# A change to a kernel

A Trainium2 kernel in Tile for eight cores. Each change is traced through the code before it is run; then its result is given, and at the end why.

## The inputs

From the reference program:

~~~python
D_MODEL = 1024
BATCH = 1
SEQ = 1024
DEPTH = 1
CHUNK = 64
CONV_DIM = 512
CONV_WIDTH = 31
SB_HEADS = 8
SB_HEAD_DIM = 64
SB_DIM = SB_HEADS * SB_HEAD_DIM
Q_BLOCK = 128
N_BRANCH = 2
PEER_HEADS = 8
PEER_KEY_DIM = 256
PEER_HALF = PEER_KEY_DIM // 2
N_KEYS = 128
N_EXPERTS = N_KEYS * N_KEYS
PEER_TOPK = 16
TOKEN_BLOCK = 128
LN_EPS = 1e-5
DEEPNORM_ALPHA = (2.0 * DEPTH) ** 0.25
DEEPNORM_BETA = (8.0 * DEPTH) ** -0.25
COL_CONV = 0
COL_Q = COL_CONV + 2 * CONV_DIM
COL_K = COL_Q + SB_DIM
COL_V = COL_K + SB_DIM
COL_GATE = COL_V + SB_DIM
IN_COLS = COL_GATE + N_BRANCH * D_MODEL
kernel_name = "hybrid_conv_stickbreak_peer_deepnorm"
_drawn_inputs = setup_float32
def setup_float32(seed: int = 0) -> dict:
    key = jax.random.key(0)
    ks = jax.random.split(key, 24)
    L, D = DEPTH, D_MODEL
    f32 = jnp.float32
    nrm = lambda k, shape, s: jax.random.normal(k, shape, f32) * s
    x = jax.random.normal(ks[0], (BATCH, SEQ, D), f32)
    w_in = nrm(ks[1], (L, D, IN_COLS), D ** -0.5)
    col_scale = jnp.ones((IN_COLS,), f32).at[COL_V:COL_GATE].set(DEEPNORM_BETA)
    w_in = w_in * col_scale
    b_in = nrm(ks[2], (L, IN_COLS), 0.02)
    conv_w_dw = nrm(ks[3], (L, CONV_WIDTH, CONV_DIM), CONV_WIDTH ** -0.5)
    conv_b_dw = nrm(ks[4], (L, CONV_DIM), 0.02)
    conv_ln_g = 1.0 + nrm(ks[5], (L, CONV_DIM), 0.02)
    conv_ln_b = nrm(ks[6], (L, CONV_DIM), 0.02)
    conv_w_pw2 = nrm(ks[7], (L, CONV_DIM, D), DEEPNORM_BETA * CONV_DIM ** -0.5)
    conv_b_pw2 = nrm(ks[8], (L, D), 0.02)
    sb_w_o = nrm(ks[9], (L, SB_DIM, D), DEEPNORM_BETA * SB_DIM ** -0.5)
    w_out = nrm(ks[10], (L, D, D), DEEPNORM_BETA * D ** -0.5)
    b_out = nrm(ks[11], (L, D), 0.02)
    ln1_g = 1.0 + nrm(ks[12], (L, D), 0.02)
    ln1_b = nrm(ks[13], (L, D), 0.02)
    peer_w_q = nrm(ks[14], (L, D, PEER_HEADS * PEER_KEY_DIM), D ** -0.5)
    peer_keys_1 = nrm(ks[15], (L, PEER_HEADS, N_KEYS, PEER_HALF), PEER_HALF ** -0.5)
    peer_keys_2 = nrm(ks[16], (L, PEER_HEADS, N_KEYS, PEER_HALF), PEER_HALF ** -0.5)
    peer_u = nrm(ks[17], (L, N_EXPERTS, D), D ** -0.5)
    peer_v = nrm(ks[18], (L, N_EXPERTS, D), DEEPNORM_BETA)
    ln2_g = 1.0 + nrm(ks[19], (L, D), 0.02)
    ln2_b = nrm(ks[20], (L, D), 0.02)
    return {"x": x, "w_in": w_in, "b_in": b_in,
            "conv_w_dw": conv_w_dw, "conv_b_dw": conv_b_dw,
            "conv_ln_g": conv_ln_g, "conv_ln_b": conv_ln_b,
            "conv_w_pw2": conv_w_pw2, "conv_b_pw2": conv_b_pw2,
            "sb_w_o": sb_w_o, "w_out": w_out, "b_out": b_out,
            "ln1_g": ln1_g, "ln1_b": ln1_b,
            "peer_w_q": peer_w_q, "peer_keys_1": peer_keys_1, "peer_keys_2": peer_keys_2,
            "peer_u": peer_u, "peer_v": peer_v,
            "ln2_g": ln2_g, "ln2_b": ln2_b}
def setup_float32(seed=0):
    import zlib
    import numpy as np
    out = dict(_drawn_inputs(seed))
    spreads = {}
    factors = {'b_in': 3.204,
     'conv_b_dw': 3.484,
     'conv_ln_g': 4.199,
     'conv_ln_b': 4.323,
     'conv_b_pw2': 2.834,
     'ln2_g': 2.836,
     'ln2_b': 2.949}
    for name, (base, spread) in spreads.items():
        noise = np.random.default_rng([zlib.crc32(name.encode()), seed]).standard_normal(out[name].shape)
        drawn = base * np.exp(spread * noise) if base else spread * noise
        out[name] = __import__('jax').numpy.asarray(drawn.astype(out[name].dtype))
    for name, factor in factors.items():
        out[name] = (out[name] * factor).astype(out[name].dtype)
    return out
def setup_inputs():
    return {k: jnp.asarray(v).astype(jnp.bfloat16) for k, v in setup_float32(0).items()}
~~~

## The kernel

This version passes the check below.

~~~python
import concourse.bass as bass
from concourse import mybir
from concourse.masks import make_identity
from concourse.kernels.custom_comms.mesh import (
    tile_mesh_allgather_device,
    tile_mesh_alltoall_device,
)
BF = mybir.dt.bfloat16
F32 = mybir.dt.float32
I32 = mybir.dt.int32
ALU = mybir.AluOpType
AF = mybir.ActivationFunctionType
GROUPS = [list(range(8))]
ALPHA = 2.0 ** 0.25
EPS = 1e-5
KB = 1024
CORES = ("core_a", "core_b", "hbm")
def input_shard_spec():
    return {
        "conv_w_dw": (None, None, CORES),
        "conv_b_dw": (None, CORES),
        "peer_u": (None, CORES, None),
        "peer_v": (None, CORES, None),
    }
def kernel(tc, ins, outs):
    nc = tc.nc
    out = outs[0]
    pid = nc.partition_id()
    x = ins["x"][0]
    w_in = ins["w_in"][0]
    arena = tc.alloc_tile_pool(name="arena", bufs=1)
    cst = tc.alloc_tile_pool(name="cst", bufs=1)
    pp = tc.alloc_tile_pool(name="pp", bufs=1, space=bass.MemoryType.PSUM)
    def at(shape, dt, off, name):
        return arena.tile(shape, dt, name=name, offset=off)
    def ps_g(name="pg"):
        return pp.tile([128, 512], F32, name=name, tag="g", bufs=2)
    def ps_o(name="po"):
        return pp.tile([128, 512], F32, name=name, tag="o", bufs=2)
    def ps_z(name="pz"):
        return pp.tile([128, 512], F32, name=name, tag="z", bufs=2)
    def ps_a(name):
        return pp.tile([128, 512], F32, name=name, tag="a", bufs=1)
    def ps_t(shape, name="pt", tag="t"):
        return pp.tile(shape, BF, name=name, tag=tag, bufs={"t": 1, "a": 1, "o": 2, "g": 2}[tag])
    class Region:
        def __init__(self, base, limit):
            self.off, self.limit, self.map = base, limit, {}
        def tile(self, shape, dt, name, bufs=1):
            if name not in self.map:
                n = mybir.dt.size(dt)
                for d in shape[1:]:
                    n *= d
                n = (n + 31) // 32 * 32
                self.map[name] = self.off
                self.off += n * bufs
                assert self.off <= self.limit, (name, self.off / KB)
            return arena.tile(shape, dt, name=name, tag=name, offset=self.map[name], bufs=bufs)
    RA = Region(120 * KB, 157 * KB)
    RT = Region(136 * KB, 157 * KB)
    RR = Region(136 * KB, 157 * KB)
    RP = Region(157 * KB, 165 * KB)
    RB = Region(165 * KB, 190 * KB)
    RS = Region(96 * KB, 120 * KB)
    UT = at([128, 8, 2048], BF, 0, "UT")
    for nm, n in (("fA1", 2048), ("fB1", 2048), ("fD1", 2048), ("h11", 2048)):
        RB.map[nm] = RB.off
        RB.off += n
    wgc = at([128, 8, 256], BF, RB.map["fA1"], "wgc")
    gsend = [at([128, 8, 2, 64], BF, RB.map[nm], f"gsend{c}") for c, nm in enumerate(("fD1", "h11"))]
    xsb = at([128, 8, 1024], BF, 32 * KB, "xsb")
    xT = at([128, 8, 1024], BF, 48 * KB, "xT")
    wout = at([128, 8, 1024], BF, 64 * KB, "wout")
    wpo = [at([128, 4, 1024], BF, (80 + 8 * b) * KB, f"wpo{b}") for b in range(2)]
    wc = RA.tile([128, 8, 320], BF, name="wc")
    xr = x.rearrange("(n p) d -> p n d", p=128)
    wr = w_in.rearrange("(k p) c -> p k c", p=128)
    for n in range(2):
        nc.sync.dma_start(out=xsb[:, n, :], in_=xr[:, n, :])
    for s in (2, 3):
        nc.sync.dma_start(out=wc[:, :, 64 * s:64 * s + 64], in_=wr[:, :, bass.ds(pid * 64 + 512 * s, 64)])
    for n in range(2, 4):
        nc.sync.dma_start(out=xsb[:, n, :], in_=xr[:, n, :])
    for s in (4, 0, 1):
        nc.sync.dma_start(out=wc[:, :, 64 * s:64 * s + 64], in_=wr[:, :, bass.ds(pid * 64 + 512 * s, 64)])
    nc.sync.dma_start(out=wgc[:], in_=wr[:, :, bass.ds(pid * 256 + 2560, 256)])
    rows = cst.tile([65, 2048], BF, name="rows")
    nc.vector.memset(rows[:], 0.0)
    for dup in range(2):
        nc.gpsimd.dma_start(out=rows[64:65, 320 + 64 * dup:384 + 64 * dup], in_=ins["conv_b_dw"][:, :])
    nc.gpsimd.dma_start(out=rows[64:65, 448:704], in_=ins["b_in"][:, bass.ds(pid * 256 + 2560, 256)])
    nc.gpsimd.dma_start(out=rows[32:33, 0:1024], in_=ins["conv_b_pw2"][:, :])
    RE = Region(148 * KB + 512, 157 * KB)
    borow = RE.tile([1, 1024], BF, name="borow")
    nc.gpsimd.dma_start(out=borow[:], in_=ins["b_out"][:, :])
    e0 = cst.tile([65, 128], BF, name="e0")
    e1 = cst.tile([65, 64], BF, name="e1")
    e12 = cst.tile([65, 64], BF, name="e12")
    e2 = cst.tile([65, 512], BF, name="e2")
    for e, ps in ((e0, (0,)), (e1, (32,)), (e12, (32, 64)), (e2, (64,))):
        nc.vector.memset(e[:], 0.0)
        for p_ in ps:
            nc.vector.memset(e[p_:p_ + 1, :], 1.0)
    vecs = cst.tile([64, 128], BF, name="vecs")
    nc.vector.memset(vecs[:], 0.0)
    nc.sync.dma_start(out=rows[64:65, 0:320].rearrange("o (s c) -> o s c", s=5), in_=ins["b_in"][:, 0:2560].rearrange("o (s c) -> o s c", s=5)[:, :, bass.ds(pid * 64, 64)])
    nc.sync.dma_start(out=vecs[0:8, :], in_=ins["ln1_g"][0].rearrange("(k p) -> k p", p=128))
    nc.sync.dma_start(out=vecs[8:16, :], in_=ins["ln1_b"][0].rearrange("(k p) -> k p", p=128))
    nc.sync.dma_start(out=vecs[16:24, 0:64], in_=ins["conv_ln_g"][0].rearrange("(k p) -> k p", p=64))
    nc.sync.dma_start(out=vecs[24:32, 0:64], in_=ins["conv_ln_b"][0].rearrange("(k p) -> k p", p=64))
    nc.sync.dma_start(out=vecs[32:63, 0:64], in_=ins["conv_w_dw"][0])
    for n in range(4, 8):
        nc.sync.dma_start(out=xsb[:, n, :], in_=xr[:, n, :])
    xo = at([128, 1024], BF, 96 * KB, "xo")
    for c in range(2):
        nc.sync.dma_start(out=xo[64 * c:64 * c + 64, :], in_=x[bass.ds(pid * 64 + 512 * c, 64), :])
    warm = cst.tile([128, 1], F32, name="warm")
    nc.gpsimd.memset(warm[:], 0.0)
    nc.scalar.activation(out=warm[:], in_=warm[:], func=AF.Sigmoid)
    bulk_dmas = []
    def bulk(dst, src):
        d = nc.sync.dma_start(out=dst, in_=src)
        bulk_dmas.append(d)
        if len(bulk_dmas) > 2:
            tc.add_manual_dep(
                d.ins, bulk_dmas[-3].ins.name,
                mybir.DependencyInfo(mybir.DependencyClass.Sync, mybir.DependencyReason.DATA), reason="bulk load pacing")
    def behind(inst, prev):
        tc.add_manual_dep(
            inst.ins, prev.ins.name,
            mybir.DependencyInfo(mybir.DependencyClass.NoSync, mybir.DependencyReason.DATA), reason="issue order")
    def load_proj_w():
        for br, src in ((1, ins["sb_w_o"][0]), (0, ins["conv_w_pw2"][0])):
            sr = src.rearrange("(k p) n -> p k n", p=128)
            for hf in range(2):
                bulk(wpo[br][:, 2 * hf:2 * hf + 2, :], sr[:, 2 * hf:2 * hf + 2, :])
        wor = ins["w_out"][0].rearrange("(k p) n -> p k n", p=128)
        for hf in range(4):
            bulk(wout[:, 2 * hf:2 * hf + 2, :], wor[:, 2 * hf:2 * hf + 2, :])
    def load_wq():
        sr = ins["peer_w_q"][0].rearrange("(k p) c -> p k c", p=128)
        for k in (3, 4, 5, 6, 7, 2, 0, 1):
            bulk(wq[k][:], sr[:, k])
    ur = ins["peer_u"][0].rearrange("(i p) d -> p i d", p=128)
    ident = cst.tile([128, 128], BF, name="ident")
    make_identity(nc, ident[:])
    maskneg = cst.tile([128, 128], BF, name="maskneg")
    nc.gpsimd.memset(maskneg[:], 0.0)
    nc.gpsimd.affine_select(out=maskneg[:], in_=maskneg[:], pattern=[[-1, 128]], compare_op=ALU.is_gt, fill=-1e30, base=0, channel_multiplier=1)
    iota_i = cst.tile([128, 128], I32, name="iota_i")
    nc.gpsimd.iota(iota_i[:], [[1, 128]], base=0, channel_multiplier=0)
    TCH = 8
    iota_r = cst.tile([128, 128, TCH], BF, name="iota_r")
    nc.gpsimd.iota(iota_r[:], [[1, 128], [0, TCH]], base=0, channel_multiplier=0, allow_small_or_imprecise_dtypes=True)
    ones_c = cst.tile([64, 64], BF, name="ones_c")
    nc.gpsimd.memset(ones_c[:], 1.0 / 512)
    ones_d = cst.tile([128, 128], BF, name="ones_d")
    nc.gpsimd.memset(ones_d[:], 1.0 / 1024)
    sel = cst.tile([128, 4, 64], BF, name="sel")
    nc.gpsimd.memset(sel[:], 0.0)
    for m in range(4):
        nc.vector.tensor_copy(
            sel[:, m, 16 * m:16 * m + 16],
            ident[:].rearrange("p (r t) -> p t r", t=16)[:, :, 0],
        )
    for r in range(1, 8):
        for m in range(4):
            nc.vector.tensor_tensor(
                out=sel[:, m, 16 * m:16 * m + 16], in0=sel[:, m, 16 * m:16 * m + 16],
                in1=ident[:, 16 * r:16 * r + 16], op=ALU.add)
    vT = cst.tile([128, 64], F32, name="vT")
    vTb = cst.tile([128, 64], BF, name="vTb")
    cgh = cst.tile([64, 16], F32, name="cgh")
    dg = cst.tile([128, 16, 128], BF, name="dg")
    def vectors():
        pt = ps_t([128, 64])
        nc.tensor.transpose(out=pt[:], in_=vecs[:], identity=ident[0:64, 0:64])
        nc.vector.tensor_copy(vT[:], pt[:])
        nc.vector.tensor_copy(vTb[:], pt[:])
        nc.vector.tensor_scalar(out=cgh[:], in0=vT[0:64, 16:32], scalar1=0.5, scalar2=None, op0=ALU.mult)
        idb = ident[0:64, 0:64].unsqueeze(1)
        for pi, po, j0, j1, tap in ((0, 0, 0, 16, 32), (1, 0, 0, 15, 33), (0, 1, 1, 16, 33), (1, 1, 0, 16, 32)):
            n = j1 - j0
            nc.gpsimd.tensor_tensor(
                out=dg[64 * pi:64 * pi + 64, j0:j1, 64 * po:64 * po + 64], in0=idb.to_broadcast([64, n, 64]),
                in1=vTb[0:64, tap:tap + 2 * n - 1:2].unsqueeze(2).to_broadcast([64, n, 64]), op=ALU.mult)
    def xpose8(dst, src_fn, eng, tag="t"):
        p = ps_t([128, 8, 128], tag=tag)
        for k in range(8):
            nc.tensor.transpose(out=p[:, k, :], in_=src_fn(k), identity=ident[:])
        if eng == "v":
            nc.vector.tensor_copy(dst, p[:])
        else:
            nc.scalar.copy(dst, p[:])
    qT = RA.tile([64, 1024], BF, name="qT")
    kT = RA.tile([64, 1024], BF, name="kT")
    vS = RA.tile([128, 8, 64], BF, name="vS")
    nc.gpsimd.memset(dg[64:128, 15, 0:64], 0.0)
    nc.gpsimd.memset(dg[0:64, 0, 64:128], 0.0)
    hT2 = RA.tile([128, 1056], BF, name="hT2")
    nc.gpsimd.memset(hT2[:, 0:30], 0.0)
    nc.gpsimd.memset(hT2[:, 1052:1056], 0.0)
    comb = [RP.tile([128, 512], BF, name=f"comb{c}") for c in range(2)]
    P = [RA.tile([128, 1032], F32, f"P{i}") for i in range(2)]
    for i in range(2):
        nc.gpsimd.memset(P[i][:, 0:1], 1.0)
    def px(n, eng, tag):
        xpose8(xT[:, :, 128 * n:128 * n + 128], lambda k: xsb[:, n, 128 * k:128 * k + 128], eng, tag)
    def proj_qk(c):
        cs = slice(512 * c, 512 * c + 512)
        pq = ps_g("pqk")
        for k in range(8):
            nc.tensor.matmul(pq[:], lhsT=wc[:, k, 128:256], rhs=xT[:, k, cs], start=(k == 0), stop=False)
        nc.tensor.matmul(pq[:], lhsT=rows[:, 128:256], rhs=e2[:], start=False, stop=True)
        nc.vector.tensor_scalar(out=qT[:, cs], in0=pq[0:64, :], scalar1=0.125, scalar2=None, op0=ALU.mult)
        nc.scalar.copy(kT[:, cs], pq[64:128, :])
    def proj_v(c):
        pv = ps_g("pv")
        for b in range(4):
            o = pv[:, 64 * b:64 * b + 64]
            for k in range(8):
                nc.tensor.matmul(o, lhsT=xT[:, k, 512 * c + 128 * b:512 * c + 128 * b + 128], rhs=wc[:, k, 256:320], start=(k == 0), stop=False)
            nc.tensor.matmul(o, lhsT=e2[:, 0:128], rhs=rows[:, 256:320], start=False, stop=True)
        nc.vector.tensor_copy(vS[:, 4 * c:4 * c + 4, :], pv[:, 0:256].rearrange("p (b d) -> p b d", b=4))
    def proj_glu(c):
        cs = slice(512 * c, 512 * c + 512)
        pa = ps_g("pag")
        for k in range(8):
            nc.tensor.matmul(pa[:], lhsT=wc[:, k, 0:128], rhs=xT[:, k, cs], start=(k == 0), stop=False)
        nc.tensor.matmul(pa[:], lhsT=rows[:, 0:128], rhs=e2[:], start=False, stop=True)
        sg = RA.tile([128, 512], F32, name="att", bufs=2)[0:64]
        nc.scalar.activation(out=sg[:], in_=pa[64:128, :], func=AF.Sigmoid)
        nc.vector.tensor_tensor(out=hT2[0:64, 30 + 512 * c:542 + 512 * c], in0=pa[0:64, :], in1=sg[:], op=ALU.mult)
        nc.vector.tensor_tensor(out=hT2[64:128, 29 + 512 * c:541 + 512 * c], in0=pa[0:64, :], in1=sg[:], op=ALU.mult)
    cst_ = {}
    def conv(c, j0, j1):
        if j0 == 0:
            cst_[c] = ps_g("pconv")[:, 0:256]
        pc = cst_[c]
        for j in range(j0, j1):
            o = 512 * c + 2 * j
            nc.tensor.matmul(pc, lhsT=dg[:, j, :], rhs=hT2[:, o:o + 511:2], start=(j == 0), stop=False)
        if j1 == 16:
            nc.tensor.matmul(pc, lhsT=rows[:, 320:448], rhs=e2[:, 0:256], start=False, stop=True)
            for par in range(2):
                nc.scalar.copy(comb[c][0:64, par:512:2], pc[64 * par:64 * par + 64, :])
    ast = {}
    sst = {}
    def Z(qb):
        n = 128 * (qb + 1)
        a_rev = RA.tile([128, 1024], F32, "a_rev", bufs=2)
        lq = qT[:, 128 * qb:128 * qb + 128]
        for s in range(0, n, 512):
            w = min(512, n - s)
            last = s + w == n
            z = ps_z("z")
            nc.tensor.matmul(z[:, 0:w], lhsT=lq, rhs=kT[:, s:s + w], start=True, stop=not last)
            if last:
                nc.tensor.matmul(z[:, w - 128:w], lhsT=ident[:], rhs=maskneg[:], start=False, stop=True)
            nc.scalar.activation(out=a_rev[:, n - s - w:n - s][:, ::-1], in_=z[:, 0:w], func=AF.Sigmoid, scale=-1.0)
        ast[qb] = a_rev
    def S(qb):
        n, a_rev = 128 * (qb + 1), ast[qb]
        Pt = P[qb % 2]
        sst[qb] = nc.vector.tensor_tensor_scan(out=Pt[:, 1:n + 1], data0=a_rev[:, 0:n], data1=a_rev[:, 0:n], initial=1.0, op0=ALU.mult, op1=ALU.bypass)
        att = RA.tile([128, 1024], BF, name="att", bufs=2)
        nc.vector.tensor_tensor(out=att[:, 0:n][:, ::-1], in0=Pt[:, 0:n], in1=Pt[:, 1:n + 1], op=ALU.subtract)
        ast[qb] = att
    def T(qb):
        att = ast[qb]
        pt = ps_t([128, 8, 128], "patt", "a")
        for b in range(qb + 1):
            nc.tensor.transpose(out=pt[:, b, :], in_=att[:, 128 * b:128 * b + 128], identity=ident[:])
        attT = RA.tile([128, 8, 128], BF, name="attT", bufs=2)
        nc.scalar.copy(attT[:, 0:qb + 1, :], pt[:, 0:qb + 1, :])
        ast[qb] = attT
    def O(qb):
        c, qo, attT = qb // 4, 128 * (qb % 4), ast[qb]
        po = pp.tile([128, 512], F32, name="po", tag="a", bufs=1)
        for b in range(qb + 1):
            nc.tensor.matmul(po[64:128, 0:128], lhsT=vS[:, b, :], rhs=attT[:, b, :], start=(b == 0), stop=(b == qb))
        nc.scalar.copy(comb[c][64:128, qo:qo + 128], po[64:128, 0:128])
    recv = [RP.tile([128, 8, 64], BF, name=f"recv{c}") for c in range(2)]
    def a2a1(c):
        tile_mesh_alltoall_device(tc, recv[c][:], comb[c][:].rearrange("p (s t) -> p s t", s=8), replica_groups=GROUPS)
    xTo = RB.tile([128, 8, 128], BF, name="xTo")
    gT = [RB.tile([128, 8, 2, 64], BF, name=f"gT{c}") for c in range(2)]
    def own_x():
        xpose8(xTo[:], lambda k: xo[:, 128 * k:128 * k + 128], "a", "o")
    def gates(c, mm):
        pg = ps_g("pgate")
        for k in range(8):
            nc.tensor.matmul(pg[:], lhsT=wgc[:, k, 128 * mm:128 * mm + 128], rhs=xT[:, k, 512 * c:512 * c + 512], start=(k == 0), stop=False)
        nc.tensor.matmul(pg[:], lhsT=rows[:, 448 + 128 * mm:576 + 128 * mm], rhs=e2[:], start=False, stop=True)
        nc.scalar.activation(out=gsend[c][:, :, mm, :], in_=pg[:].rearrange("p (s t) -> p s t", s=8), func=AF.Sigmoid)
    def a2a_gates(c):
        tile_mesh_alltoall_device(
            tc, gT[c][:].rearrange("p r m t -> p r (m t)"), gsend[c][:].rearrange("p s m t -> p s (m t)"), replica_groups=GROUPS)
    keysT = cst.tile([128, 16, 128], BF, name="keysT")
    kst = []
    def load_keys():
        kraw = at([128, 8, 2, 128], BF, 40 * KB, "kraw")[:]
        bulk(kraw[:, :, 0, :], ins["peer_keys_1"][0].rearrange("h k d -> k h d"))
        bulk(kraw[:, :, 1, :], ins["peer_keys_2"][0].rearrange("h k d -> k h d"))
        kst.append(kraw)
    def keys(q):
        kraw = kst[0]
        xpose8(keysT[:, 8 * q:8 * q + 8, :], lambda k: kraw[:, 4 * q + k // 2, k % 2, :], "a")
    ust = {}
    def load_u(qs):
        for q in qs:
            if q < 3:
                t = RS.tile([128, 4096], BF, "stream", bufs=3)[:].rearrange("p (i d) -> p i d", i=4)
            else:
                t = at([128, 4, 1024], BF, 32 * KB, "u3")[:]
            for hf in range(2):
                bulk(t[:, 2 * hf:2 * hf + 2, :], ur[:, 4 * q + 2 * hf:4 * q + 2 * hf + 2, :])
            ust[q] = t
    def U(i, eng, tag):
        xpose8(UT[:, :, 128 * i:128 * i + 128], lambda k: ust[i // 4][:, i % 4, 128 * k:128 * k + 128], eng, tag)
    rsR = {"c": RB, "1": RB, "2": RR}
    def rsqrt(v, shape, tag, between=()):
        y = rsR[tag].tile(shape, F32, name="rs_y" + tag)
        t = rsR[tag].tile(shape, F32, name="rs_t" + tag)
        between = list(between)
        def fill():
            if between:
                between.pop(0)()
        yi = y[:].bitcast(I32)
        nc.vector.tensor_scalar(out=yi, in0=v.bitcast(I32), scalar1=1, scalar2=None, op0=ALU.arith_shift_right)
        fill()
        nc.vector.tensor_scalar(out=yi, in0=yi, scalar1=-1.0, scalar2=float(0x5F3759DF), op0=ALU.mult, op1=ALU.add)
        fill()
        for _ in range(2):
            nc.vector.scalar_tensor_tensor(out=t[:], in0=y[:], scalar=-0.5, in1=y[:], op0=ALU.mult, op1=ALU.mult)
            fill()
            nc.vector.tensor_tensor(out=t[:], in0=t[:], in1=v, op=ALU.mult)
            fill()
            nc.vector.scalar_tensor_tensor(out=y[:], in0=t[:], scalar=1.5, in1=y[:], op0=ALU.add, op1=ALU.mult)
        return y
    def bc(ap, n):
        return ap.unsqueeze(1).to_broadcast([ap.shape[0], n, ap.shape[1]])
    def bcl(ap, n):
        return ap.unsqueeze(2).to_broadcast([ap.shape[0], ap.shape[1], n])
    x1hi = [RP.tile([128, 8, 64], BF, name=f"x1hi{c}") for c in range(2)]
    x1lo = [RP.tile([128, 8, 64], BF, name=f"x1lo{c}") for c in range(2)]
    zkeep = {}
    bst = {}
    class Half:
        def __init__(self, c):
            self.c = c
            self.cs = slice(64 * c, 64 * c + 64)
        def f(self, x):
            return RB.tile([128, 8, 64], F32, name=f"f{x}{self.c}")
        def h(self):
            return RB.tile([128, 8, 64], BF, name=f"h1{self.c}", bufs=2)
        def mean_c(self):
            hc = recv[self.c][0:64, :, :]
            pm = ps_o("pm")
            for r in range(8):
                nc.tensor.matmul(pm[0:64, 0:64], lhsT=ones_c[:], rhs=hc[:, r, :], start=(r == 0), stop=(r == 7))
            self.zc = self.f("A")[0:64]
            nc.vector.tensor_tensor(out=self.zc[:], in0=hc, in1=bc(pm[0:64, 0:64], 8), op=ALU.subtract)
            self.sq = self.h()[0:64]
            nc.vector.tensor_tensor(out=self.sq[:], in0=self.zc[:], in1=self.zc[:], op=ALU.mult)
        def var_c(self):
            pv = ps_o("pvar")
            for r in range(8):
                nc.tensor.matmul(pv[0:64, 0:64], lhsT=ones_c[:], rhs=self.sq[:, r, :], start=(r == 0), stop=(r == 7))
            var = RB.tile([64, 64], F32, name="varc")
            nc.vector.tensor_scalar(out=var[:], in0=pv[0:64, 0:64], scalar1=EPS, scalar2=None, op0=ALU.add)
            rs = rsqrt(var[:], [64, 64], "c")
            zc = self.zc
            nc.vector.tensor_tensor(out=zc[:], in0=zc[:], in1=bc(rs[:], 8), op=ALU.mult)
            nc.vector.tensor_tensor(out=zc[:], in0=zc[:], in1=bcl(cgh[:, 0:8], 64), op=ALU.mult)
            nc.vector.tensor_tensor(out=zc[:], in0=zc[:], in1=bcl(cgh[:, 8:16], 64), op=ALU.add)
        def silu(self):
            zc = self.zc
            th = self.f("B")[0:64]
            nc.scalar.activation(out=th[:], in_=zc[:], func=AF.Tanh)
            self.sc = self.h()[:, 0:4, :]
            for par in range(2):
                nc.vector.scalar_tensor_tensor(
                    out=self.sc[64 * par:64 * par + 64], in0=th[:, par:8:2, :], scalar=1.0, in1=zc[:, par:8:2, :], op0=ALU.add, op1=ALU.mult)
        def heads(self):
            self.ao = RB.tile([128, 4, 64], BF, name=f"ao{self.c}")
            for par in range(2):
                nc.scalar.copy(self.ao[64 * par:64 * par + 64], recv[self.c][64:128, par:8:2, :])
        def py(self, br):
            p = ps_o("py")
            src = self.ao if br else self.sc
            for m in range(8):
                o = p[:, 64 * m:64 * m + 64]
                if br == 0:
                    nc.tensor.matmul(o, lhsT=rows[:, 128 * m:128 * m + 128], rhs=e1[:], start=True, stop=False)
                for k in range(4):
                    nc.tensor.matmul(o, lhsT=wpo[br][:, k, 128 * m:128 * m + 128], rhs=src[:, k, :], start=(br == 1 and k == 0), stop=(k == 3))
            self.p = p
        def gated(self, br):
            t = self.f("D" if br else "A")
            nc.vector.scalar_tensor_tensor(
                out=t[:], in0=self.p[:].rearrange("p (m t) -> p m t", m=8), scalar=1.0 / ALPHA,
                in1=gT[self.c][:, 4 * br:4 * br + 4].rearrange("p r m t -> p (r m) t"), op0=ALU.mult, op1=ALU.mult)
            if br:
                self.t2 = t
            else:
                self.pre = self.h()
                nc.vector.tensor_tensor(out=self.pre[:], in0=t[:], in1=self.t2[:], op=ALU.add)
        def residual(self):
            self.pz = ps_o("pzz")
            for m in range(8):
                o = self.pz[:, 64 * m:64 * m + 64]
                nc.tensor.matmul(o, lhsT=ident[:], rhs=xTo[:, m, self.cs], start=(m == 0), stop=False)
                nc.tensor.matmul(o, lhsT=rows[:, 1024 + 128 * m:1152 + 128 * m], rhs=e12[:], start=False, stop=False)
        def mix(self):
            for m in range(8):
                o = self.pz[:, 64 * m:64 * m + 64]
                for k in range(8):
                    nc.tensor.matmul(o, lhsT=wout[:, k, 128 * m:128 * m + 128], rhs=self.pre[:, k, :], start=False, stop=(m == 7 and k == 7))
            self.pz3 = self.pz[:].rearrange("p (m t) -> p m t", m=8)
            self.zb = self.h()
            nc.scalar.copy(self.zb[:], self.pz3)
        def mean_1(self):
            pm = ps_o("pm1")
            for m in range(8):
                nc.tensor.matmul(pm[:, 0:64], lhsT=ones_d[:], rhs=self.zb[:, m, :], start=(m == 0), stop=(m == 7))
            mean = RB.tile([128, 64], F32, name="mean1")
            nc.vector.tensor_copy(mean[:], pm[:, 0:64])
            self.z1 = self.f("A")
            nc.vector.tensor_tensor(out=self.z1[:], in0=self.pz3, in1=bc(mean[:], 8), op=ALU.subtract)
            self.sq1 = self.h()
            nc.vector.tensor_tensor(out=self.sq1[:], in0=self.z1[:], in1=self.z1[:], op=ALU.mult)
        def var_1(self):
            z1 = self.z1
            pv = ps_o("pv1")
            for m in range(8):
                nc.tensor.matmul(pv[:, 0:64], lhsT=ones_d[:], rhs=self.sq1[:, m, :], start=(m == 0), stop=(m == 7))
            var = RB.tile([128, 64], F32, name="var1")
            nc.vector.tensor_scalar(out=var[:], in0=pv[:, 0:64], scalar1=EPS / ALPHA ** 2, scalar2=None, op0=ALU.add)
            rs = rsqrt(var[:], [128, 64], "1")
            nc.vector.tensor_tensor(out=z1[:], in0=z1[:], in1=bc(rs[:], 8), op=ALU.mult)
            nc.vector.tensor_tensor(out=z1[:], in0=z1[:], in1=bcl(vT[:, 0:8], 64), op=ALU.mult)
            nc.vector.tensor_tensor(out=x1hi[self.c][:], in0=z1[:], in1=bcl(vT[:, 8:16], 64), op=ALU.add)
            zkeep[self.c] = z1
    def residual_lo(c):
        z1 = zkeep[c]
        lo = nc.vector.tensor_tensor(out=z1[:], in0=z1[:], in1=bcl(vT[:, 8:16], 64), op=ALU.add)
        behind(lo, sst[7])
        nc.vector.tensor_tensor(out=x1lo[c][:], in0=z1[:], in1=x1hi[c][:], op=ALU.subtract)
    x1all = [at([128, 8, 512], BF, (120 + 8 * c) * KB, f"x1all{c}") for c in range(2)]
    def ag_x1(c):
        tile_mesh_allgather_device(tc, x1all[c][:], x1hi[c][:].rearrange("p k t -> p (k t)"), "R p f -> S p R f", replica_groups=GROUPS)
    wq = [at([128, 2048], BF, (32 + 4 * k) * KB, f"wq{k}") for k in range(8)]
    NC_ = 50
    tst = {}
    def topk_q(c):
        qTb = RT.tile([128, 16, 64], BF, name="qTb")
        qTl = RT.tile([128, 16, 64], BF, name="qTl")
        for hf in range(2):
            pq = ps_o("pq")
            for mm in range(8):
                m = 8 * hf + mm
                for k in range(8):
                    nc.tensor.matmul(pq[:, 64 * mm:64 * mm + 64], lhsT=wq[k][:, 128 * m:128 * m + 128], rhs=x1hi[c][:, k, :], start=(k == 0), stop=(k == 7))
            pq3 = pq[:].rearrange("p (m t) -> p m t", m=8)
            nc.scalar.copy(qTb[:, 8 * hf:8 * hf + 8, :], pq3)
            nc.vector.tensor_tensor(out=qTl[:, 8 * hf:8 * hf + 8, :], in0=pq3, in1=qTb[:, 8 * hf:8 * hf + 8, :], op=ALU.subtract)
        tst[c] = qTb, qTl, [None, None]
    def topk_scores(c, s):
        qTb, qTl, v = tst[c]
        ps = ps_a("psc")
        for h in range(8):
            hg, hl = h // 4, h % 4
            nc.tensor.matmul(ps[64 * hg:64 * hg + 64, 128 * hl:128 * hl + 128], lhsT=qTb[:, 2 * h + s, :], rhs=keysT[:, 2 * h + s, :], start=True, stop=False)
            nc.tensor.matmul(ps[64 * hg:64 * hg + 64, 128 * hl:128 * hl + 128], lhsT=qTl[:, 2 * h + s, :], rhs=keysT[:, 2 * h + s, :], start=False, stop=True)
        pk = RT.tile([128, 4, 128], F32, name="pk")
        nc.vector.scalar_tensor_tensor(
            out=pk[:].bitcast(I32), in0=ps[:].bitcast(I32).rearrange("p (h k) -> p h k", h=4), scalar=-128,
            in1=iota_i[:].unsqueeze(1).to_broadcast([128, 4, 128]), op0=ALU.bitwise_and, op1=ALU.bitwise_or)
        vv = RT.tile([128, 4, 16], F32, name=f"vv{s}")
        for hl in range(4):
            tmp = RT.tile([128, 128], F32, name="tmpk", bufs=2)
            nc.vector.max(out=vv[:, hl, 0:8], in_=pk[:, hl, :])
            nc.vector.match_replace(out=tmp[:], in_to_replace=vv[:, hl, 0:8], in_values=pk[:, hl, :], imm_value=-3e38)
            nc.vector.max(out=vv[:, hl, 8:16], in_=tmp[:])
        v[s] = vv
    def topk_rest(c):
        v = tst[c][2]
        ii = RT.tile([128, 2, 4, 16], I32, name="ii")
        fi = RT.tile([128, 2, 4, 16], F32, name="fi")
        for s in range(2):
            nc.vector.tensor_scalar(out=ii[:, s], in0=v[s][:].bitcast(I32), scalar1=127, scalar2=None, op0=ALU.bitwise_and)
            nc.vector.tensor_scalar(out=fi[:, s], in0=ii[:, s], scalar1=float(131072 if s == 0 else 1024), scalar2=None, op0=ALU.mult)
        cs = RT.tile([128, 4, NC_], F32, name="cs")
        ci = RT.tile([128, 4, NC_], F32, name="ci")
        o = 0
        for r in range(9):
            n = 16 // (r + 1) if r < 8 else 8
            for eng, dst, a, b in ((nc.vector, cs, v[0][:], v[1][:]), (nc.vector, ci, fi[:, 0], fi[:, 1])):
                if r < 8:
                    i0, i1 = a[:, :, r:r + 1].to_broadcast([128, 4, n]), b[:, :, 0:n]
                else:
                    i0, i1 = a[:, :, 8:16], b[:, :, 0:1].to_broadcast([128, 4, 8])
                eng.tensor_tensor(out=dst[:, :, o:o + n], in0=i0, in1=i1, op=ALU.add)
            o += n
        assert o == NC_
        def top16(dst, src, low):
            for hl in range(4):
                tmp = RT.tile([128, NC_], F32, name="tmpc", bufs=2)
                nc.vector.max(out=dst[:, hl, 0:8], in_=src[:, hl, :])
                nc.vector.match_replace(out=tmp[:], in_to_replace=dst[:, hl, 0:8], in_values=src[:, hl, :], imm_value=low)
                nc.vector.max(out=dst[:, hl, 8:16], in_=tmp[:])
        m16 = RT.tile([128, 4, 16], F32, name="m16")
        top16(m16, cs, -3e38)
        d = RT.tile([128, 4, NC_], F32, name="dd")
        nc.vector.tensor_tensor(out=d[:], in0=cs[:], in1=m16[:, :, 0:1].to_broadcast([128, 4, NC_]), op=ALU.subtract)
        nc.scalar.activation(out=d[:], in_=d[:], func=AF.Exp)
        nc.vector.tensor_scalar(out=d[:], in0=d[:], scalar1=1023.0, scalar2=8388608.0, op0=ALU.mult, op1=ALU.add)
        nc.vector.scalar_tensor_tensor(out=d[:], in0=d[:], scalar=8388608.0, in1=ci[:], op0=ALU.subtract, op1=ALU.add)
        mk = RT.tile([128, 4, NC_], F32, name="mk")
        nc.vector.tensor_tensor(out=mk[:], in0=cs[:], in1=m16[:, :, 15:16].to_broadcast([128, 4, NC_]), op=ALU.is_ge)
        nc.vector.tensor_tensor(out=d[:], in0=d[:], in1=mk[:], op=ALU.mult)
        k16 = RT.tile([128, 4, 16], F32, name="k16")
        top16(k16, d, -1.0)
        ki = RT.tile([128, 64], I32, name="ki")
        nc.vector.tensor_copy(ki[:], k16[:].rearrange("p h r -> p (h r)"))
        dec = RT.tile([128, 3, 64], I32, name="dec")
        nc.vector.tensor_scalar(out=dec[:, 0], in0=ki[:], scalar1=17, scalar2=None, op0=ALU.arith_shift_right)
        nc.vector.tensor_scalar(out=dec[:, 1], in0=ki[:], scalar1=10, scalar2=127, op0=ALU.arith_shift_right, op1=ALU.bitwise_and)
        nc.vector.tensor_scalar(out=dec[:, 2], in0=ki[:], scalar1=1023, scalar2=None, op0=ALU.bitwise_and)
        sel3 = RT.tile([128, 3, 64], BF, name="sel3")
        nc.vector.tensor_copy(sel3[:, 0:2], dec[:, 0:2])
        gf = RT.tile([128, 4, 16], F32, name="gf")
        nc.vector.tensor_copy(gf[:].rearrange("p h r -> p (h r)"), dec[:, 2])
        gs = RT.tile([128, 4], F32, name="gs")
        nc.vector.reduce_sum(out=gs[:], in_=gf[:], axis=mybir.AxisListType.X)
        nc.vector.reciprocal(out=gs[:], in_=gs[:])
        nc.vector.tensor_tensor(out=sel3[:, 2].rearrange("p (h r) -> p h r", h=4), in0=gf[:], in1=bcl(gs[:], 16), op=ALU.mult)
        pt = ps_t([128, 3, 64], "psel")
        for a in range(3):
            for hg in range(2):
                rws = slice(64 * hg, 64 * hg + 64)
                nc.tensor.transpose(out=pt[rws, a, :], in_=sel3[rws, a, :], identity=ident[rws, rws])
        idxT = RT.tile([128, 3, 64], BF, name="idxT", bufs=2)
        nc.scalar.copy(idxT[:], pt[:])
        return idxT
    def topk(c):
        topk_q(c)
        topk_scores(c, 0)
        topk_scores(c, 1)
        return topk_rest(c)
    GTs = [at([128, 8, 1024], BF, 32 * KB, f"GT{c}") for c in range(2)]
    Gsb = [at([128, 128, 64], BF, 48 * KB, f"Gsb{c}") for c in range(2)]
    RO = Region(112 * KB, 120 * KB)
    def build_g(c, idxT):
        for t0 in range(0, 64, TCH):
            ohs = []
            for a in range(2):
                oh = RO.tile([128, 128, TCH], BF, name=f"oh{a}", bufs=2)
                nc.vector.tensor_tensor(out=oh[:], in0=iota_r[:], in1=bc(idxT[:, a, t0:t0 + TCH], 128), op=ALU.is_equal)
                if a == 0:
                    nc.vector.tensor_tensor(out=oh[:], in0=oh[:], in1=bc(idxT[:, 2, t0:t0 + TCH], 128), op=ALU.mult)
                ohs.append(oh)
            for u in range(0, TCH, 4):
                pg = ps_g("pG")
                for t in range(4):
                    nc.tensor.matmul(pg[:, 128 * t:128 * t + 128], lhsT=ohs[1][:, :, u + t], rhs=ohs[0][:, :, u + t], start=True, stop=True)
                nc.scalar.copy(Gsb[c][:, :, t0 + u:t0 + u + 4].rearrange("p i t -> p t i"), pg[:].rearrange("p (t i) -> p t i", t=4))
    def a2a_g(c):
        tile_mesh_alltoall_device(tc, GTs[c][:], Gsb[c][:].rearrange("p (s i) t -> p s (i t)", s=8), replica_groups=GROUPS)
    act = [[at([128, 8, 512], BF, (b + 8 * h) * KB, f"act{b}{h}") for h in range(2)] for b in (96, 165)]
    def mm1(c, units=range(16)):
        for i in units:
            pa = ps_z("pmm1")
            for k in range(8):
                nc.tensor.matmul(pa[:], lhsT=UT[:, k, 128 * i:128 * i + 128], rhs=x1all[c][:, :, 64 * k:64 * k + 64], start=(k == 0), stop=(k == 7))
            nc.scalar.activation(
                out=act[c][i // 8][:, i % 8, :].rearrange("p (m r t) -> p r m t", m=4, r=8),
                in_=pa[:].rearrange("p (r m t) -> p r m t", r=8, m=4), func=AF.Gelu)
    def ga(c):
        for i in range(16):
            a = act[c][i // 8][:, i % 8, :].rearrange("p (m r t) -> p m r t", m=4, r=8)
            g = GTs[c][:, :, 64 * i:64 * i + 64].rearrange("p r (m t) -> p m r t", m=4)
            (nc.gpsimd if i % 4 == 3 else nc.vector).tensor_tensor(out=a, in0=a, in1=g, op=ALU.mult)
    V = at([128, 16, 1024], BF, 64 * KB, "V")
    def load_v():
        vr = ins["peer_v"][0].rearrange("(i p) d -> p i d", p=128)
        for q in range(4):
            bulk(V[:, 4 * q:4 * q + 4, :], vr[:, 4 * q:4 * q + 4, :])
    redr = {}
    def mm2(c, ms=range(4), hook=None):
        for m in ms:
            red = RR.tile([128, 1024], BF, name="red", bufs=2)
            for hf in range(2):
                po = ps_z("pmm2")
                for i in range(16):
                    lhsT = act[c][i // 8][:, i % 8, 128 * m:128 * m + 128]
                    nc.tensor.matmul(po[:], lhsT=lhsT, rhs=V[:, i, 512 * hf:512 * hf + 512], start=(i == 0), stop=(i == 15))
                if hf == 0:
                    nc.scalar.mul(red[:, 0:512], po[:], 1.0 / ALPHA)
                    if hook is not None:
                        hook()
                else:
                    nc.scalar.mul(red[:, 512:768], po[:, 0:256], 1.0 / ALPHA)
                    nc.vector.tensor_scalar(out=red[:, 768:1024], in0=po[:, 256:512], scalar1=1.0 / ALPHA, scalar2=None, op0=ALU.mult)
            rr = RR.tile([128, 1024], BF, name="rr", bufs=4)
            tile_mesh_alltoall_device(tc, rr[:], red[:], "R (S p) f -> S (R p) f", {"p": 16}, replica_groups=GROUPS)
            redr[c, m] = rr
    g2 = at([64, 1024], BF, 157 * KB, "g2")
    b2 = at([64, 1024], BF, 159 * KB, "b2")
    def load_ln2():
        nc.sync.dma_start(out=g2[:], in_=ins["ln2_g"][0:1, :].to_broadcast([64, 1024]))
        nc.sync.dma_start(out=b2[:], in_=ins["ln2_b"][0:1, :].to_broadcast([64, 1024]))
    class Final:
        def __init__(self, c, m0, m1, base, ps=ps_o):
            self.ps = ps
            self.a = c, m0, m1, base
            self.n, self.t0 = 16 * (m1 - m0), 16 * m0
        def rows_of_x1(self):
            c, m0, m1, _ = self.a
            n, t0 = self.n, self.t0
            self.f = [self.ps("fin") for _ in range(2)]
            for hf in range(2):
                o = self.f[hf]
                for kk in range(4):
                    for part in (x1hi, x1lo):
                        nc.tensor.matmul(o[0:n, 128 * kk:128 * kk + 128], lhsT=part[c][:, 4 * hf + kk, t0:t0 + n], rhs=ident[:], start=(kk == 0 and part is x1hi), stop=False)
        def sums(self):
            c, m0, m1, _ = self.a
            n, t0 = self.n, self.t0
            self.st = RR.tile([64, 2, 6], F32, name="st", bufs=2)
            for hf in range(2):
                o = self.f[hf]
                for m in range(m0, m1):
                    nc.tensor.matmul(o[0:n, :], lhsT=sel[:, m, t0:t0 + n], rhs=redr[c, m][:, 512 * hf:512 * hf + 512], start=False, stop=(m == m1 - 1))
                nc.vector.bn_stats(out=self.st[0:n, hf, :], in_=o[0:n, :])
        def norm(self):
            c, m0, m1, base = self.a
            n, t0, st, f = self.n, self.t0, self.st, self.f
            mv = RR.tile([64, 2], F32, name="mv", bufs=2)
            nc.vector.bn_aggr(out=mv[0:n], in_=st[0:n])
            y = RR.tile([64, 1024], F32, name="y")
            yb = RR.tile([64, 1024], BF, name="yb", bufs=2)
            def centre(q):
                cols = slice(256 * q, 256 * q + 256)
                nc.vector.scalar_tensor_tensor(
                    out=y[0:n, cols], in0=f[q // 2][0:n, 256 * (q % 2):256 * (q % 2) + 256], scalar=mv[0:n, 0:1],
                    in1=g2[0:n, cols], op0=ALU.subtract, op1=ALU.mult)
            var = RR.tile([64, 1], F32, name="var2")
            nc.vector.tensor_scalar(out=var[0:n], in0=mv[0:n, 1:2], scalar1=EPS / ALPHA ** 2, scalar2=None, op0=ALU.add)
            rs = rsqrt(var[0:n], [n, 1], "2", [lambda q=q: centre(q) for q in range(4)])
            nc.vector.scalar_tensor_tensor(out=yb[0:n], in0=y[0:n], scalar=rs[:], in1=b2[0:n], op0=ALU.mult, op1=ALU.add)
            self.yb = yb
        def gather(self):
            c, m0, m1, base = self.a
            n, t0, yb = self.n, self.t0, self.yb
            oall = at([n, 8, 1024], BF, base * KB, f"oall{c}{m0}")
            tile_mesh_allgather_device(tc, oall[:], yb[0:n], "R p f -> S p R f", replica_groups=GROUPS)
            q = 8 * 16 // n if n > 16 else 8
            for r in range(0, 8, q):
                dst = out[0, 512 * c:512 * c + 512, :].rearrange("(r t) d -> t r d", t=64)[t0:t0 + n, r:r + q, :]
                nc.sync.dma_start(out=dst, in_=oall[:, r:r + q, :])
    def final(c, m0, m1, base):
        f = Final(c, m0, m1, base)
        f.rows_of_x1()
        f.sums()
        f.norm()
        f.gather()
    boaf = RE.tile([1, 1024], F32, name="boaf")
    boh = RE.tile([1, 1024], BF, name="boh")
    nc.vector.tensor_scalar(out=boaf[:], in0=borow[:], scalar1=1.0 / ALPHA, scalar2=None, op0=ALU.mult)
    nc.vector.tensor_copy(boh[:], boaf[:])
    nc.vector.tensor_copy(rows[32:33, 1024:2048], boh[:])
    nc.vector.tensor_tensor(out=rows[64:65, 1024:2048], in0=boaf[:], in1=boh[:], op=ALU.subtract)
    load_proj_w()
    b0, b1 = Half(0), Half(1)
    ET = mybir.EngineType
    with tc.manual_schedule(engines={ET.PE, ET.Activation, ET.DVE}):
        for n in range(4):
            px(n, "va"[n % 2], "oto"[n % 3])
        proj_qk(0)
        vectors()
        proj_v(0)
        proj_glu(0)
        Z(0)
        S(0)
        Z(1)
        own_x()
        px(4, "v", "t")
        T(0)
        S(1)
        Z(2)
        gates(0, 0)
        px(5, "a", "t")
        O(0)
        T(1)
        S(2)
        Z(3)
        px(6, "v", "t")
        O(1)
        gates(0, 1)
        a2a_gates(0)
        T(2)
        S(3)
        conv(0, 0, 8)
        px(7, "a", "o")
        O(2)
        conv(0, 8, 16)
        T(3)
        O(3)
        a2a1(0)
        proj_qk(1)
        proj_v(1)
        b0.mean_c()
        b0.heads()
        proj_glu(1)
        load_u((0, 1, 2, 3))
        load_keys()
        load_wq()
        b0.var_c()
        b0.py(1)
        gates(1, 0)
        gates(1, 1)
        a2a_gates(1)
        U(0, "a", "t")
        b0.silu()
        b0.gated(1)
        U(1, "a", "t")
        Z(4)
        b0.py(0)
        S(4)
        U(2, "a", "t")
        b0.residual()
        Z(5)
        conv(1, 0, 8)
        b0.gated(0)
        U(3, "a", "t")
        b0.mix()
        S(5)
        T(4)
        conv(1, 8, 16)
        b0.mean_1()
        O(4)
        U(4, "a", "t")
        b0.var_1()
        ag_x1(0)
        U(5, "a", "g")
        U(12, "a", "g")
        T(5)
        U(13, "a", "t")
        O(5)
        Z(6)
        S(6)
        U(14, "a", "g")
        U(15, "a", "g")
        Z(7)
        S(7)
        keys(0)
        T(6)
        keys(1)
        O(6)
        U(6, "v", "g")
        U(7, "a", "g")
        topk_q(0)
        T(7)
        U(8, "v", "t")
        O(7)
        a2a1(1)
        mm1(0, [0])
        topk_scores(0, 0)
        U(9, "a", "g")
        mm1(0, [1])
        U(10, "v", "g")
        mm1(0, [2])
        U(11, "a", "t")
        topk_scores(0, 1)
        mm1(0, [3])
        b1.mean_c()
        b1.heads()
        mm1(0, [4])
        b1.var_c()
        b1.py(1)
        mm1(0, [5, 6])
        b1.silu()
        b1.gated(1)
        mm1(0, [7])
        b1.py(0)
        b1.residual()
        b1.gated(0)
        mm1(0, [8])
        b1.mix()
        mm1(0, [9])
        b1.mean_1()
        mm1(0, [10])
        b1.var_1()
        ag_x1(1)
    topk_idx = [topk_rest(0)]
    build_g(0, topk_idx[0])
    a2a_g(0)
    residual_lo(0)
    topk_idx.append(topk(1))
    residual_lo(1)
    load_v()
    load_ln2()
    mm1(0, range(11, 16))
    build_g(1, topk_idx[1])
    mm1(1)
    ga(0)
    a2a_g(1)
    mm2(0)
    ga(1)
    final(0, 0, 4, 48)
    mm2(1, range(0, 2))
    with tc.manual_schedule(engines={ET.PE, ET.Activation, ET.DVE}):
        fa = Final(1, 0, 2, 0)
        fb = Final(1, 2, 3, 16)
        fc = Final(1, 3, 4, 32, ps_g)
        def hook_a():
            fa.rows_of_x1()
            fa.sums()
            fa.norm()
        def hook_b():
            fb.rows_of_x1()
            fb.sums()
            fb.norm()
            fc.rows_of_x1()
        mm2(1, [2], hook_a)
        fa.gather()
        mm2(1, [3], hook_b)
        fb.gather()
        fc.sums()
        fc.norm()
        fc.gather()
    for p in (pp, cst, arena):
        p.release()
~~~

## The check

Each version is built for the chip and then run in the instruction-level simulator with its race detector on. The run must end, and the outputs must be finite and agree with the reference within bounds. A version can fail by a data race, a semaphore race, a deadlock, NaN or inf, wrong values, a read of memory that it has not written, or a refusal by the build. The simulator fills memory that was never written with NaN and refuses most reads of bytes that still belong to an earlier tile. Tile gives a tile its slot at its first write; tiles of one tag take their slots in the order in which the code first writes them, while other ready work may be reordered; a deadlock over slots is found when the kernel is built.

## Change 1, to the kernel above

~~~diff
--- before.py
+++ after.py
@@ -139,7 +139,7 @@
             bulk(wout[:, 2 * hf:2 * hf + 2, :], wor[:, 2 * hf:2 * hf + 2, :])
     def load_wq():
         sr = ins["peer_w_q"][0].rearrange("(k p) c -> p k c", p=128)
-        for k in (3, 4, 5, 6, 7, 2, 0, 1):
+        for k in range(8):
             bulk(wq[k][:], sr[:, k])
     ur = ins["peer_u"][0].rearrange("(i p) d -> p i d", p=128)
     ident = cst.tile([128, 128], BF, name="ident")
@@ -299,7 +299,7 @@
     keysT = cst.tile([128, 16, 128], BF, name="keysT")
     kst = []
     def load_keys():
-        kraw = at([128, 8, 2, 128], BF, 40 * KB, "kraw")[:]
+        kraw = at([128, 8, 2, 128], BF, RB.map["fA1"], "kraw")[:]
         bulk(kraw[:, :, 0, :], ins["peer_keys_1"][0].rearrange("h k d -> k h d"))
         bulk(kraw[:, :, 1, :], ins["peer_keys_2"][0].rearrange("h k d -> k h d"))
         kst.append(kraw)
@@ -309,10 +309,7 @@
     ust = {}
     def load_u(qs):
         for q in qs:
-            if q < 3:
-                t = RS.tile([128, 4096], BF, "stream", bufs=3)[:].rearrange("p (i d) -> p i d", i=4)
-            else:
-                t = at([128, 4, 1024], BF, 32 * KB, "u3")[:]
+            t = RS.tile([128, 4096], BF, "stream", bufs=3)[:].rearrange("p (i d) -> p i d", i=4)
             for hf in range(2):
                 bulk(t[:, 2 * hf:2 * hf + 2, :], ur[:, 4 * q + 2 * hf:4 * q + 2 * hf + 2, :])
             ust[q] = t
@@ -690,7 +687,6 @@
         T(0)
         S(1)
         Z(2)
-        gates(0, 0)
         px(5, "a", "t")
         O(0)
         T(1)
@@ -698,83 +694,85 @@
         Z(3)
         px(6, "v", "t")
         O(1)
-        gates(0, 1)
-        a2a_gates(0)
+        conv(0, 0, 8)
         T(2)
         S(3)
-        conv(0, 0, 8)
         px(7, "a", "o")
         O(2)
         conv(0, 8, 16)
         T(3)
         O(3)
         a2a1(0)
-        proj_qk(1)
-        proj_v(1)
+        gates(0, 0)
+        gates(0, 1)
+        a2a_gates(0)
         b0.mean_c()
         b0.heads()
-        proj_glu(1)
-        load_u((0, 1, 2, 3))
-        load_keys()
-        load_wq()
+        proj_qk(1)
         b0.var_c()
         b0.py(1)
+        proj_v(1)
+        proj_glu(1)
+        load_u((0, 1, 2))
+        load_wq()
         gates(1, 0)
-        gates(1, 1)
-        a2a_gates(1)
-        U(0, "a", "t")
         b0.silu()
         b0.gated(1)
-        U(1, "a", "t")
         Z(4)
         b0.py(0)
         S(4)
-        U(2, "a", "t")
+        gates(1, 1)
+        a2a_gates(1)
         b0.residual()
+        b0.gated(0)
+        U(0, "a", "t")
+        b0.mix()
         Z(5)
-        conv(1, 0, 8)
-        b0.gated(0)
-        U(3, "a", "t")
-        b0.mix()
         S(5)
         T(4)
-        conv(1, 8, 16)
+        U(1, "a", "t")
         b0.mean_1()
         O(4)
-        U(4, "a", "t")
+        conv(1, 0, 8)
+        U(2, "a", "t")
         b0.var_1()
         ag_x1(0)
+        U(3, "a", "g")
+        conv(1, 8, 16)
+        T(5)
+        U(4, "a", "t")
+        load_u((3,))
+        load_keys()
+        Z(6)
+        O(5)
+        S(6)
         U(5, "a", "g")
-        U(12, "a", "g")
-        T(5)
-        U(13, "a", "t")
-        O(5)
-        Z(6)
-        S(6)
-        U(14, "a", "g")
-        U(15, "a", "g")
+        U(6, "a", "t")
         Z(7)
+        topk_q(0)
         S(7)
-        keys(0)
         T(6)
-        keys(1)
+        U(7, "a", "g")
         O(6)
-        U(6, "v", "g")
-        U(7, "a", "g")
-        topk_q(0)
+        U(8, "v", "t")
+        U(9, "a", "g")
         T(7)
-        U(8, "v", "t")
+        U(10, "v", "t")
         O(7)
         a2a1(1)
+        keys(0)
+        keys(1)
         mm1(0, [0])
         topk_scores(0, 0)
-        U(9, "a", "g")
+        U(11, "a", "g")
         mm1(0, [1])
-        U(10, "v", "g")
+        U(12, "v", "t")
         mm1(0, [2])
-        U(11, "a", "t")
+        U(13, "a", "g")
         topk_scores(0, 1)
         mm1(0, [3])
+        U(14, "a", "t")
+        U(15, "a", "g")
         b1.mean_c()
         b1.heads()
         mm1(0, [4])
~~~

### Trace

1. The diff, hunk by hunk.
 - `load_wq`: the order becomes 0 to 7. `wq[0..3]` lie at 32 to 48 KB (over `xsb`), `wq[4..7]` at 48 to 64 KB (over `xT`).
 - `load_keys`: `kraw` moves from 40 KB to `RB.map["fA1"]`, which is 165 KB, over `wgc` and later `fA1`/`fB1`.
 - `load_u`: quarter 3 is no longer `u3` at 32 KB but a fourth tile of tag `stream`, bufs=3, at 96, 104 and 112 KB.
 - The manual schedule: gates, conv, proj, U, keys and `topk_q(0)` move. `topk_q(0)` now stands between `Z(7)` and `S(7)`. `U(12)` to `U(15)` now follow `mm1(0, [0])`.

2. The order of `wq`. Could a load wait on something behind it? `wq[0..3]` need `xsb` free, and its last reader is `px(7)`. `wq[4..7]` need `xT` free, and its last readers are `gates(1, 1)`, well before `topk_q(0)`. What precedes `gates(1, 1)` needs `wpo`, loaded by `load_proj_w` earlier, and none of the later bulk loads. The pacing edge goes only to `bulk_dmas[-3]`, backwards. No cycle arises here.

3. `kraw` at 165 KB. Its size is 8*2*128*2 = 4096 bytes per partition, 165 to 169 KB, exactly the bytes of `wgc`. The last reader of `wgc` is `gates(1, 1)`, before `load_keys()`. The next user is `self.f("A")` of `b1`, first written in `b1.mean_c()`, and `keys(0)` and `keys(1)` stand before it. So `kraw` has a free interval, and both halves are written before `keys` transposes them.

4. The gates of half 0 move behind `a2a1(0)`. Who reads `gT[0]` first? `b0.gated(1)`, and `a2a_gates(0)` precedes it in the code. `gates(0, 0)` and `gates(0, 1)` read `wgc` and `xT`, neither yet overwritten. `conv(0, 0, 8)` reads `hT2` to column 14+511 = 525, written by `proj_glu(0)`. `conv(1, ...)` still follows `proj_glu(1)`. These moves close.

5. The tag `stream`. u0, u1 and u2 take three slots; u3 needs one back. The last reader of u0 is `U(3)`, that of u1 is `U(7)`, that of u2 is `U(11)`. The first slot to come free is u0's. If slots are handed out from the base upward, u0 is at 96 to 104 KB and so is u3. `act[0][0]` is `at([128, 8, 512], BF, 96 KB)`, 8192 bytes, the same range. Its first write is the Gelu of `mm1(0, [0])`, which stands before `U(12)` to `U(15)`, the readers of u3. On the Activation queue that Gelu would wait for the release of u3. PE would run on through `mm1(0, [1])` and come to `mm1(0, [2])`, whose z tile (bufs=2) needs the first Gelu done. `U(13)` lies behind it. That is a cycle, provided u3 lands in the slot at 96 KB. The printed lines do not state the slot choice, so this one is strong but rests on it.

6. `topk_q(0)` moved ahead of `S(7)`. What bytes do `qTb` and `qTl` take? `RT` starts at 136 KB, which is byte 16384 counted from 120 KB. `qTb` is 16*64*2 = 2048 bytes: 16384 to 18432. `qTl` is 18432 to 20480. The layout of `RA`, which starts at 120 KB, follows first use of each name:
 - `wc` 8*320*2 = 5120, to 5120
 - `qT` 2048, to 7168
 - `kT` 2048, to 9216
 - `vS` 8*64*2 = 1024, to 10240
 - `hT2` 1056*2 = 2112, to 12352
 - `P0` 1032*4 = 4128, to 16480
 - `P1` 4128, to 20608

 So `qTb` covers the last 96 bytes of `P0` and the head of `P1`, and `qTl` lies wholly inside `P1`.

7. When is `P1` released? `S(qb)` uses `Pt = P[qb % 2]`, so `P1` serves qb = 1, 3, 5 and 7. `P` is one tile per index, made once, so its release follows its last accessor, which is `S(7)`: the scan writing `Pt[:, 1:n + 1]` and the subtract reading `Pt[:, 0:n]`, both on DVE. In the earlier order `S(7)` stood before `topk_q(0)`; now it stands behind.

8. Can the machine get past this? The block fixes the order on PE, Activation and DVE. In `topk_q(0)` the first write of `qTb` is `nc.scalar.copy(qTb[:, 8 * hf:8 * hf + 8, :], pq3)`, which needs the bytes of `P1`, hence `S(7)` finished. DVE reaches `nc.vector.tensor_tensor(out=qTl[...], in0=pq3, in1=qTb[...])` before `S(7)`, and that subtract needs both `qTb` written and the bytes of `P1` for `qTl`. The copy waits for `S(7)`; `S(7)` waits in DVE order behind the subtract; the subtract waits for the copy. The Trainium skill states that the VectorE and ScalarE queues are strict FIFO, so nothing later can pass. Even without `qTb`, the subtract alone waits for a release that only instructions behind it on its own queue can give. The cycle does not depend on timing or on slot choice.

9. The other moves, briefly. `keys(0)` and `keys(1)` write `keysT` before `topk_scores(0, 0)`. `mm1(0, [k])` reads columns of `UT` that earlier `U` calls wrote: units 0 to 3 from `U(0)` to `U(3)`, and unit 10 in the block from `U(10)`. Tags `t`, `g`, `o` and `a` are each evacuated by a copy next to the use. No operand changes engine or memory kind, and no new bytes go past a region limit.

10. Weighing. Two slot cycles were found. The one between `topk_q(0)` and `S(7)` over `P1` holds on every schedule, because the three engines' order is pinned. The one between `act[0][0]` and u3 depends on the slot at 96 KB. Both are waits that cannot end, and slot waits come up while the kernel is built, before any value or race could be observed. The forecast is a deadlock, found at the build.

Verdict before the run: it deadlocks (chance of passing: 4 in 100).

### Result

The version deadlocked.

~~~text
concourse.bass_interp.DeadlockException: Deadlock detected!
Tile g2_268 (needed by I-2378, InstDMACopy from kernel.py::609) is waiting for a slot of tag 'offset=160768 bytes=2048 bufs=1 align_bytes=32' of pool 'arena' (bufs=1); live tiles on the bytes of that tag's free slots: comb1_234.
Tile V_267 (needed by I-2374, InstDMACopy from kernel.py::122) is waiting for a slot of tag 'offset=65536 bytes=32768 bufs=1 align_bytes=32' of pool 'arena' (bufs=1); live tiles on the bytes of that tag's free slots: wout_116, wpo0_117, wpo1_118.
Tile qTb_1107 (needed by I-1174, InstTensorCopy from kernel.py::463) is waiting for a slot of tag 'qTb' (without tag= or offset=, a tile's tag is its name) of pool 'arena' (bufs=1); live tiles on the bytes of that tag's free slots: P1_236.
Tile b2_269 (needed by I-2379, InstDMACopy from kernel.py::610) is waiting for a slot of tag 'offset=162816 bytes=2048 bufs=1 align_bytes=32' of pool 'arena' (bufs=1); live tiles on the bytes of that tag's free slots: recv1_240.
If tiles on the same bytes must be live at the same time, give one of them other bytes, for example with offset= or a larger ring window.
Core 0, ins I-1175, InstTensorTensor from kernel.py::464 deadlocked waiting for instruction I-1174, InstTensorCopy from kernel.py::463 to complete in instruction I-1175
Core 0, ins I-1241, InstTensorCopy from kernel.py::463 deadlocked waiting for instruction I-1174, InstTensorCopy from kernel.py::463 to start in instruction I-1241
Core 0, ins I-1242, InstTensorTensor from kernel.py::464 deadlocked waiting for instruction I-1241, InstTensorCopy from kernel.py::463 to complete in instruction I-1242
Core 0, ins I-1242, InstTensorTensor from kernel.py::464 deadlocked waiting for instruction I-1175, InstTensorTensor from kernel.py::464 to start in instruction I-1242
Core 0, ins I-1243, InstTensorScalarPtr from kernel.py::265 deadlocked waiting for instruction I-1242, InstTensorTensor from kernel.py::464 to start in instruction I-1243
[cut]
~~~

## Trying a fix

Steps 6 to 8 found it: qTb_1107, first written by I-1174 (line 463), waits for P1_236, and I-1175 (line 464) waits for I-1174. `S(7)` must precede `topk_q(0)`. Step 5's conditional cycle is mended too: all remaining stream readers go before the first Gelu into `act[0][0]`.

~~~diff
--- before.py
+++ after.py
@@ -750,6 +750,6 @@
         U(6, "a", "t")
         Z(7)
+        S(7)
         topk_q(0)
-        S(7)
         T(6)
         U(7, "a", "g")
@@ -763,15 +763,15 @@
         keys(0)
         keys(1)
+        U(11, "a", "g")
+        U(12, "v", "t")
+        U(13, "a", "g")
+        U(14, "a", "t")
+        U(15, "a", "g")
         mm1(0, [0])
         topk_scores(0, 0)
-        U(11, "a", "g")
         mm1(0, [1])
-        U(12, "v", "t")
         mm1(0, [2])
-        U(13, "a", "g")
         topk_scores(0, 1)
         mm1(0, [3])
-        U(14, "a", "t")
-        U(15, "a", "g")
         b1.mean_c()
         b1.heads()
~~~

With `S(7)` ahead on DVE, `P1` comes free before `qTb` and `qTl` need its bytes. All sixteen `U` calls now precede `mm1(0, [0])`, so whichever of the three stream slots u3 takes, no reader waits behind the Gelu. No byte total grows, and the tags `g` and `t` keep their evacuations close. The remaining risk is a fault hidden in the moved collectives or late loads; the traced dependencies show none. Chance of passing: 85 in 100.

The patched version passed the check.

The run confirms that the patched order builds and passes in the simulator; it was not run on a chip. The swap cures the fault and gives up issuing `topk_q(0)` ahead of `S(7)`. The other hunk, never tested alone, may order more than needed: it gives up interleaving `U(11)` to `U(15)` with `mm1`. In "`S(7)` must precede `topk_q(0)`", "must" is too strong: other bytes for `qTb` and `qTl` would also break the cycle.

## Why change 1 failed

The deciding rule, from the code and the message: in a fixed engine order, a tile may not need bytes whose last user stands, on its engine, behind an instruction that waits for those bytes, be it the new tile's first write or a dependent of that write. The kernel before the change has the same overlap of `RT` with `P1`, and was protected because `S(7)` stood before `topk_q(0)`.

On a chip. The build stops while the instructions are being ordered, so no program exists and nothing reaches a chip.

The trace in hindsight. Steps 6 to 8 decided it, and they hold. Step 4 is false in "to column 14+511 = 525": the slice end is exclusive, so the last column read is 524. Step 9 is false in "each evacuated by a copy next to the use": `py` is read by the `scalar_tensor_tensor` of `gated`, and `pzz` again by the subtract in `mean_1`. Step 9 is also false in "No operand changes engine": the evacuating copy of `U(6)` goes from VectorE to ScalarE, and that of `U(12)` goes the other way; neither has a part in the deadlock. Step 5 rested on a guess about slot choice, as it said. The runs leave it open: no `act` or `stream` tile is in the printed lines, and in the patched version every `U` call stands before `mm1(0, [0])`, so that cycle cannot arise whichever slot u3 takes.

To carry over. When calls are reordered under a manual schedule, add up the bytes of regions that overlap, and check that nothing ahead of the last user of each old tile on its engine, and nothing else that it waits for, is the first write of the new tile or waits for it. Keeping that last user ahead of the first write and of its dependents in the code, as before the change, is the simple way to be sure, though not the only one.
